# A change to a kernel

A Trainium2 kernel in raw Bass. Each change is traced through the code before it is run; then its result is given, and at the end why.

## The inputs

From the reference program:

~~~python
D_MODEL = 2048
BATCH = 1
SEQ = 256
DEPTH = 2
HEAD_DIM = 128
FOX_HEADS = 8
DSA_HEADS = 8
MLA_HEADS = 8
BRANCH_WIDTH = FOX_HEADS * HEAD_DIM
N_BRANCH = 3
IDX_HEADS = 16
IDX_DIM = 64
TOPK_MAX = 256
Q_LORA = 512
KV_LORA = 512
QK_NOPE = 128
QK_ROPE = 64
V_DIM = 128
ROPE_THETA = 10000.0
BLOCK = 128
EPS = 1e-6
IN_SPLITS = (
    BRANCH_WIDTH, BRANCH_WIDTH, BRANCH_WIDTH, FOX_HEADS,
    BRANCH_WIDTH, BRANCH_WIDTH, BRANCH_WIDTH,
    IDX_HEADS * IDX_DIM, IDX_DIM, IDX_HEADS,
    Q_LORA, KV_LORA, QK_ROPE,
    N_BRANCH * BRANCH_WIDTH,
    N_BRANCH * D_MODEL,
)
D_IN = sum(IN_SPLITS)
kernel_name = 'hybrid_gated_fox_dsa_mla'
_drawn_inputs = setup_inputs
def setup_inputs(seed: int = 0) -> dict:
    key = jax.random.key(seed)
    ks = jax.random.split(key, 12)
    nrm = jax.random.normal
    f32 = jnp.float32
    return {
        'x': nrm(ks[0], (BATCH, SEQ, D_MODEL), f32),
        'norm_g': 1.0 + 0.02 * nrm(ks[1], (DEPTH, D_MODEL), f32),
        'w_in': nrm(ks[2], (DEPTH, D_MODEL, D_IN), f32) * D_MODEL ** -0.5,
        'forget_b': 3.0 + 0.5 * nrm(ks[3], (DEPTH, FOX_HEADS), f32),
        'q_norm_g': 1.0 + 0.02 * nrm(ks[4], (DEPTH, Q_LORA), f32),
        'w_q_up': nrm(ks[5], (DEPTH, Q_LORA, MLA_HEADS * (QK_NOPE + QK_ROPE)), f32) * Q_LORA ** -0.5,
        'kv_norm_g': 1.0 + 0.02 * nrm(ks[6], (DEPTH, KV_LORA), f32),
        'w_kv_up': nrm(ks[7], (DEPTH, KV_LORA, MLA_HEADS * (QK_NOPE + V_DIM)), f32) * KV_LORA ** -0.5,
        'w_branch': nrm(ks[8], (DEPTH, N_BRANCH, BRANCH_WIDTH, D_MODEL), f32) * BRANCH_WIDTH ** -0.5,
        'w_out': nrm(ks[9], (DEPTH, D_MODEL, D_MODEL), f32) * D_MODEL ** -0.5,
        'final_norm_g': 1.0 + 0.02 * nrm(ks[10], (D_MODEL,), f32),
    }
def setup_inputs(seed=0):
    import zlib
    import numpy as np
    out = dict(_drawn_inputs(seed))
    spreads = {}
    factors = {'norm_g': 3.964, 'q_norm_g': 8.0, 'kv_norm_g': 8.0, 'final_norm_g': 2.866}
    for name, (base, spread) in spreads.items():
        noise = np.random.default_rng([zlib.crc32(name.encode()), seed]).standard_normal(out[name].shape)
        drawn = base * np.exp(spread * noise) if base else spread * noise
        out[name] = __import__('jax').numpy.asarray(drawn.astype(out[name].dtype))
    for name, factor in factors.items():
        out[name] = (out[name] * factor).astype(out[name].dtype)
    return out
~~~

## The kernel

This version passes the check below. Parts that the changes do not touch are left out, as marked.

~~~python
from contextlib import ExitStack
import numpy as np
import concourse.bass as bass
from concourse import mybir
F32 = mybir.dt.float32
F32R = mybir.dt.float32r
ALU = mybir.AluOpType
ACT = mybir.ActivationFunctionType
AX_X = mybir.AxisListType.X
P = 128
SEQ, D, DEPTH = 256, 2048, 2
TT = SEQ // P
KT = D // P
HEADS, HD = 8, 128
BW = HEADS * HD
IDX_HEADS, IDX_DIM = 16, 64
N_SEL = min(256, SEQ // 4)
LORA, ROPE = 512, 64
LT = LORA // P
QW = HD + ROPE
# ... lines 21 to 23 left out
SCALE = HD ** -0.5
MLA_SCALE = QW ** -0.5
IDX_SCALE = (IDX_HEADS * IDX_DIM) ** -0.5
C_FQ, C_FG = 0, 3 * BW
C_DQ = C_FG + HEADS
C_IQ = C_DQ + 3 * BW
C_IK = C_IQ + IDX_HEADS * IDX_DIM
# ... lines 31 to 33 left out
C_KPE = C_CKV + LORA
# ... lines 35 to 37 left out
FOX, DSA, MLA = 0, 1, 2
CW = 512
QCW = 2 * QW
N_IK, N_IW, N_KPE, N_FG = 0, 64, 80, 144
NW = N_FG + HEADS
# ... lines 43 to 45 left out
B_IQ, B_NARROW, B_IQ1, B_DQ, B_DV = 0, 1, 2, 3, 7
# ... lines 47 to 56 left out
class Order:
    def __init__(self, events, credit=0):
        self.at = {e: i for i, e in enumerate(events)}
        self.layer, self.credit = len(events), credit
# ... lines 61 to 66 stand in the diff
    def __init__(self, engine, sem, layer):
        self.engine, self.sem, self.layer, self.n = engine, sem, layer, 0
    def __call__(self, l, ins):
        ins.then_inc(self.sem, 1)
        self.n += 1
        self.engine.wait_ge(self.sem, l * self.layer + self.n)
    def close(self):
        assert self.n == self.layer, (self.n, self.layer)
def head_pairs(branch):
# ... lines 76 to 89 stand in the diff
    return [("gate", branch, bank)] + [(m, branch, c) for m in ("merge", "proj") for c in range(bank, 4, 2)]
FREED = [
    Order([("v", DSA, 0)] + branch_chunks(DSA, 0) + [("gate", MLA, 0), ("q", 1), ("q", 3), ("k", 1), ("k", 3)]
          + branch_chunks(MLA, 0)[1:] + [("v", FOX, 0)] + branch_chunks(FOX, 0)[:-2]),
# ... lines 94 to 96 left out
ROWS = [
    Order([("iq", 0), ("iq", 1), ("qk", DSA, 0), ("qk", DSA, 2), ("code", 0), ("q", 0), ("q", 2), ("k", 0),
           ("k", 2), ("qk", FOX, 0), ("qk", FOX, 2)]),
    Order([("narrow",), ("qk", DSA, 1), ("qk", DSA, 3), ("code", 1), ("q", 1), ("q", 3), ("k", 1), ("k", 3),
           ("qk", FOX, 1), ("qk", FOX, 3)]),
# ... lines 102 to 114 stand in the diff
            return ctx.enter_context(nc.sbuf_tensor(name, shape, dt))
        def sem(name):
            return ctx.enter_context(nc.semaphore(name))
        raw = sb("raw", [P, RING, 2 * CW])
        w_hi = sb("w_hi", [P, RING, 2 * CW], F32R)
        w_lo = sb("w_lo", [P, RING, 2 * CW], F32R)
        h_hi = sb("h_hi", [P, KT, SEQ], F32R)
        h_lo = sb("h_lo", [P, KT, SEQ], F32R)
        o_hi = sb("o_hi", [P, HEADS, SEQ], F32R)
# ... lines 124 to 130 stand in the diff
        iqT = th[:, 0, :].rearrange("p (b t) -> p b t", b=8)
        ev = sb("ev", [P, TT, CW])
        nat = sb("nat", [P, 2, TT, CW])
        ikT = sb("ikT", [P, SEQ])
# ... lines 135 to 142 left out
        iw = sb("iw", [P, TT, IDX_HEADS])
        lf = sb("lf", [P, 4, TT, HEADS])
        cumq = sb("cumq", [P, TT, HEADS])
        cumT = sb("cumT", [P, SEQ])
        peak = sb("peak", [P, 2, 2, TT])
        sums = sb("sums", [P, 2, TT])
# ... lines 149 to 154 stand in the diff
        mask = sb("mask", [P, TW])
        ones = sb("ones", [P, P])
        nsel = sb("nsel", [HEADS, HEADS, P])
        g_h = sb("g_h", [P, KT])
        g_c = sb("g_c", [P, 2 * LT])
        fb = sb("fb", [P, HEADS])
        fin_g = gs[:, :, :].rearrange("p a n -> p (a n)")
        ident, tri, diag = sq[:, 0, :], sq[:, 1, :], sq[:, 2, :]
        G = ctx.enter_context(nc.psum_tensor("G", [P, 2, TT, CW], F32))
        X = ctx.enter_context(nc.psum_tensor("X", [P, 2, CW], F32))
# ... lines 165 to 167 left out
        raw_ready = [sem(f"raw_ready{i}") for i in range(RING)]
        hi_ready = sem("hi_ready")
        unit_split = sem("unit_split")
        unit_done = sem("unit_done")
        freed = [sem("freed0"), sem("freed1")]
# ... lines 173 to 183 stand in the diff
        nope_ready = sem("nope_ready")
        index_used = sem("index_used")
        fabs_ready, flog_ready, logf_ready = sem("fabs_ready"), sem("flog_ready"), sem("logf_ready")
        peak_ready, prob_ready = sem("peak_ready"), sem("prob_ready")
        pv_done, og_ready, ot_done, ot_hi, ot_used = (sem(n) for n in ("pv_done", "og_ready", "ot_done", "ot_hi",
# ... lines 189 to 195 stand in the diff
        fin_in, out_ready, out_stored = sem("fin_in"), sem("out_ready"), sem("out_stored")
        block = ctx.enter_context(nc.Block())
        x_v = x.rearrange("a (t p) d -> p (a t) d", p=P)
        o_v = out.rearrange("a (t p) d -> p (a t) d", p=P)
        TILES = ((0, P), (P, TW))
        @block.sync
        def _(sp):
            def load(l, b, src, width=CW):
                for p in range(UNITS):
                    sp.wait_ge(unit_split, l * U_LAYER + (UNITS * b + p + 1))
                    sp.dma_start(raw[:, p % RING, 0:2 * width], src[p]).then_inc(raw_ready[p % RING], 16)
            def load_wide(l, first, end):
# ... lines 208 to 222 stand in the diff
                load(l, B_IQ, w_wide[l, 0])
                load(l, B_NARROW, w_narrow[l], NW)
# ... lines 225 to 230 stand in the diff
                sp.wait_ge(x_parked, 16 * l + 16)
                sp.dma_start(xy[:, :, :], x_park).then_inc(x_back, 16)
                load_wide(l, B_OUT + 1, BODIES)
            sp.wait_ge(x_chunk, CHUNKS * DEPTH + 1)
            sp.dma_start(fin_g, final_norm_g.unsqueeze(0).broadcast_to([P, D])).then_inc(fin_in, 16)
            for c in range(CHUNKS):
                at = slice(c * CW, (c + 1) * CW)
                sp.wait_ge(out_ready, c + 1)
                sp.dma_start(o_v[:, :, at], xy[:, :, at]).then_inc(out_stored, 16)
            sp.wait_ge(out_stored, 16 * CHUNKS)
        @block.tensor
        def _(pe):
            def fill(l, event):
                pe.wait_ge(x_used, X_FILLS.before(l, event) + X_CREDIT)
            def units(l, b, width, plan, hi, lo):
                for p in range(UNITS):
                    ks, bank, start, stop, before = plan(p)
# ... lines 248 to 250 left out
                    for i, k in enumerate(ks):
                        for t in range(TT):
                            dst = G[:, bank, t, 0:width]
                            at = slice(t * P, (t + 1) * P)
# ... lines 255 to 279 left out
            def transposes(l, event, blocks):
                i = parity(event)
                pe.wait_ge(rows_ready[i], ROWS[i].after(l, event))
# ... lines 283 to 295 left out
            def scores(l, branch, pair):
                fill(l, ("scores", branch, pair))
                for e in range(2):
                    h = 2 * pair + e
                    for t, (a, z) in enumerate(TILES):
                        at, keys, dst = slice(t * P, (t + 1) * P), slice(0, (t + 1) * P), X[:, e, a:z]
# ... lines 302 to 308 left out
            def turn_probs(l, branch, pair):
                pe.wait_ge(prob_ready, PAIRS.after(l, (branch, pair)))
# ... lines 311 to 315 left out
            def values(l, branch, pair):
                pe.wait_ge(x_used, X_FILLS.after(l, ("probs", branch, pair)) + X_CREDIT)
# ... lines 318 to 323 left out
            def turn_heads(l, branch, pair):
                pe.wait_ge(og_ready, PAIRS.after(l, (branch, pair)))
# ... lines 326 to 330 left out
            def attend(l, b, branch, first=0):
# ... lines 332 to 356 left out
                    b += 1
                pe.wait_ge(ot_used, PAIRS.after(l, (branch, 3)) + 1)
                for c in (0, 2):
                    for p in proj_units(l, b + c // 2, branch, c):
# ... lines 361 to 389 stand in the diff
                    pass
                transposes(l, ("iq", 0), 4)
                for p in w_in_units(l, B_IQ1, 1, None):
# ... lines 393 to 398 stand in the diff
                        pe.matmul(X[:, 0, HEADS:2 * HEADS], ones[:, :], lf[:, 3, 0, :], start=True, stop=False)
                        pe.matmul(X[:, 0, HEADS:2 * HEADS], tri, lf[:, 3, 1, :], start=False, stop=True)
                        pe.matmul(X[0:HEADS, 1, 0:P], lf[:, 3, 0, :], tri, start=True, stop=True)
                        pe.matmul(X[0:HEADS, 1, P:SEQ], lf[:, 3, 0, :], ones[:, :], start=True, stop=False)
# ... lines 403 to 420 left out
                pe.wait_ge(x_used, X_FILLS.after(l, ("code", 1)) + X_CREDIT)
# ... lines 422 to 439 left out
                for c in range(CHUNKS):
                    before = (x_chunk, CHUNKS * l + (CHUNKS + c - 1)) if c > 1 else out_of(l, c, "proj", FOX, 2 + c)
                    for p in w_in_units(l, B_OUT + c, c % 2, before):
                        if c == 0 and p == 3:
# ... lines 444 to 449 stand in the diff
            def units(l, b, width=CW):
                for p in range(UNITS):
                    act.wait_ge(raw_ready[p % RING], l * (16 * LOADS_LAYER) + 16 * (2 * b + p // RING + 1))
                    act.wait_ge(unit_done, l * U_LAYER + (UNITS * b + p + 1))
                    act.copy(w_hi[:, p % RING, 0:2 * width], raw[:, p % RING, 0:2 * width]).then_inc(hi_ready, 1)
                    yield p
            def chunk_in(l, b, p=UNITS - 1):
                act.wait_ge(unit_done, l * U_LAYER + (UNITS * b + p + 1 + RING))
            def filled(l, event):
                act.wait_ge(x_done, X_FILLS.after(l, event))
            def gate(l, b, branch, c):
# ... lines 461 to 471 stand in the diff
                for e in range(2):
                    for t, (a, z) in enumerate(TILES):
                        last = act.activation(prob[:, e, a:z], prob[:, e, a:z], ACT.Exp, scale=scale,
                                              bias=peak[:, 1, e, t:t + 1], accum_out=sums[:, e, t:t + 1])
                last.then_inc(prob_ready, 1)
            def take_probs(l, branch, pair):
                filled(l, ("probs", branch, pair))
                act.copy(probT[:, :, :], X[:, :, 0:TW]).then_inc(x_used, 1)
# ... lines 480 to 488 stand in the diff
                for t in range(TT):
                    last = act.copy(nat[:, j % 2, t, 0:2 * HD].rearrange("p (e d) -> p e d", e=2), src[:, t, :, 0, :])
                last.then_inc(rows_ready[j % 2], 1)
                for t in range(TT):
                    last = act.copy(vv[:, t, 2 * j * HD:2 * (j + 1) * HD].rearrange("p (e d) -> p e d", e=2),
                                    src[:, t, :, 1, :])
                last.then_inc(freed[1 - j % 2], 1)
            def take_keys(l, j):
                filled(l, ("k", j))
                act.copy(qkT[:, 1, 2 * j:2 * j + 2, :], X[:, 0, :].rearrange("p (e t) -> p e t", e=2))\
                   .then_inc(x_used, 1)
# ... lines 500 to 505 left out
            def take_queries(l, j):
                filled(l, ("q", j))
                act.copy(qkT[:, 0, 2 * j:2 * j + 2, :], X[:, 0, :].rearrange("p (e t) -> p e t", e=2))
                act.copy(qrT[:, j, :], X[:, 1, 0:SEQ]).then_inc(x_used, 1)
            def take_four(l, event, dst):
                filled(l, event)
                act.copy(dst, X[:, :, :].rearrange("p a (h t) -> p (a h) t", h=2)).then_inc(x_used, 1)
# ... lines 513 to 550 left out
            def root(l, event):
                act.wait_ge(var_ready, NORMS.after(l, event))
                link(l, act.activation(ms[:, 2, :], ms[:, 1, :], ACT.Ln))
                act.activation(ms[:, 3, :], ms[:, 2, :], ACT.Exp, scale=-0.5).then_inc(root_ready, 1)
            def take_upper(l, event, hi, g=None):
# ... lines 556 to 558 left out
                else:
                    for j in range(4):
                        last = act.activation(hi[:, j, :], XT[:, j * SEQ:(j + 1) * SEQ], ACT.Copy,
                                              scale=g[:, j:j + 1])
                last.then_inc(hi_taken, 1)
            def take_x(l, g):
                take_upper(l, ("x", g), h_hi[:, 4 * g:4 * g + 4, :], g_h[:, 4 * g:4 * g + 4])
# ... lines 566 to 591 stand in the diff
                    if p == 1:
                        take_four(l, ("iq", 0), iqT[:, 0:4, :])
                    if p == 3:
                        act.wait_ge(fabs_ready, l + 1)
                        link(l, act.activation(lf[:, 2, :, :], lf[:, 1, :, :], ACT.Exp, scale=-1.0))
                        act.activation(lf[:, 2, :, :], lf[:, 2, :, :], ACT.Ln, bias=1.0).then_inc(flog_ready, 1)
                    if p == 5:
                        filled(l, ("narrow",))
                        act.copy(ikT[:, :], X[:, 0, 0:SEQ])
                        act.copy(kpT[:, :], X[:, 0, SEQ:2 * SEQ]).then_inc(x_used, 1)
                for b in range(B_DQ, B_DG):
                    n = b - B_DQ - 1
                    for p in units(l, b):
                        if b == B_DV + 1 and p == 1:
                            take_values(l, b - 1, 0)
                        if 0 <= n < 4 and (p == 2 or p == 7):
# ... lines 608 to 610 left out
                            act.activation(prob[:, :, :], X[:, :, 0:TW], ACT.Relu).then_inc(x_used, 1)
# ... lines 612 to 619 left out
                for i, b in enumerate((B_CKV, B_MG0)):
                    for p in units(l, b):
                        if p == 1:
# ... lines 623 to 627 left out
                            last.then_inc(squared, 1)
# ... lines 629 to 650 left out
                        take_keys(l, 1)
                attend(l, B_MG1, MLA, first=1)
                for b in range(B_FQ, B_FG):
                    n = b - B_FQ - 1
# ... lines 655 to 661 stand in the diff
                            take_four(l, ("qk", FOX, n), qkT[:, n // 2, 4 * (n % 2):4 * (n % 2) + 4, :])
                attend(l, B_FG, FOX)
                for c in range(CHUNKS):
# ... lines 665 to 674 stand in the diff
            act.activation(ms[:, 3, :], ms[:, 2, :], ACT.Exp, scale=-0.5).then_inc(root_ready, 1)
        @block.vector
        def _(dve):
            link = Links(dve, dve_link, DVE_LINKS)
# ... lines 679 to 687 left out
            def filled(l, event):
                dve.wait_ge(x_done, X_FILLS.after(l, event))
            def rotate(l, t1, src, dst, table, heads, dim):
                half = dim // 2
                for t in range(TT):
                    cos = table[:, 0, t, :].unsqueeze(1).broadcast_to([P, heads, dim])
                    dve.tensor_tensor(t1[:, t], src[:, t], cos, ALU.mult)
                    sin = table[:, 1, t, :].unsqueeze(1).broadcast_to([P, heads, dim])
                    dve.tensor_tensor(dst[:, t, :, 0:half], src[:, t, :, half:dim], sin[:, :, 0:half], ALU.mult)
                    last = dve.tensor_tensor(dst[:, t, :, half:dim], src[:, t, :, 0:half], sin[:, :, half:dim],
                                             ALU.mult)
                return last
            def rotate_chunk(l, b, bank, i, table, heads, dim):
                chunk_in(l, b)
                src = G[:, bank, :, :].rearrange("p t (h d) -> p t h d", h=heads)
                t1 = ev[:, :, :].rearrange("p t (h d) -> p t h d", h=heads)
                dst = nat[:, i, :, :].rearrange("p t (h d) -> p t h d", h=heads)
                link(l, rotate(l, t1, src, dst, table, heads, dim))
                dve.tensor_tensor(nat[:, i, :, :], nat[:, i, :, :], ev[:, :, :], ALU.add).then_inc(rows_ready[i], 1)
            def norm_factor(l, event, width):
# ... lines 708 to 713 stand in the diff
                dve.wait_ge(root_ready, NORMS.after(l, event))
                link(l, dve.tensor_tensor(ms[:, 4, :], ms[:, 3, :], ms[:, 3, :], ALU.mult))
# ... lines 716 to 721 stand in the diff
                if g is None:
                    last = dve.tensor_tensor(lo, X[:, :, :].rearrange("p a (h t) -> p (a h) t", h=2),
                                             hi.bitcast(F32), ALU.subtract)
# ... lines 725 to 729 left out
                last.then_inc(x_used, 1)
            def gate(l, branch, c):
                dve.wait_ge(tanh_ready, TANHS.after(l, ("gate", branch, c)))
                dve.scalar_tensor_tensor(out=gs[:, :, c * CW:(c + 1) * CW], in0=ev[:, :, :], scalar=1.0,
                                         in1=G[:, c, :, :], op0=ALU.add, op1=ALU.mult).then_inc(freed[c], 1)
            def logits(l, branch, pair):
# ... lines 736 to 747 left out
                last.then_inc(x_used, 1)
                dve.wait_ge(x_used, X_FILLS.after(l, ("scores", branch, pair)) + X_CREDIT)
                for t, (a, z) in enumerate(TILES):
                    last = dve.tensor_reduce(peak[:, 0, :, t], prob[:, :, a:z], AX_X, ALU.max)
                link(l, last)
                scale = MLA_SCALE if branch == MLA else SCALE
                dve.tensor_scalar(peak[:, 1, :, :], peak[:, 0, :, :], -scale, None, ALU.mult).then_inc(peak_ready, 1)
# ... lines 755 to 761 stand in the diff
                    for t in range(TT):
                        last = dve.scalar_tensor_tensor(out=og[:, e, t, :], in0=PV[:, e, t, :],
                                                        scalar=rinv[:, e, t:t + 1], in1=gs[:, t, h],
                                                        op0=ALU.mult, op1=ALU.mult)
                last.then_inc(og_ready, 1)
            def rest_of_heads(l, branch, pair):
                dve.wait_ge(ot_hi, PAIRS.after(l, (branch, pair)))
                at = slice(2 * pair, 2 * pair + 2)
                dve.tensor_tensor(o_lo[:, at, :], OT[:, :, :], o_hi[:, at, :].bitcast(F32), ALU.subtract)\
                   .then_inc(ot_used, 1)
            def project(l, b, branch, c):
# ... lines 773 to 775 left out
                at = slice(c * CW, (c + 1) * CW)
# ... lines 777 to 783 left out
                last.then_inc(y_chunk if branch == FOX else freed[c % 2], 1)
            def rest_of_x(l, g):
                at = slice(4 * g, 4 * g + 4)
                take_lower(l, ("x", g), h_hi[:, at, :], h_lo[:, at, :], g_h[:, at])
            def rest_of_y(l, g):
                at = slice(4 * g, 4 * g + 4)
                take_lower(l, ("y", g), h_hi[:, at, :], h_lo[:, at, :])
            def add_out(l, c):
# ... lines 792 to 802 stand in the diff
                        if branch == DSA and c == 0 and p == 2:
                            link(l, dve.tensor_scalar(dbias[:, :], score[:, :], TAKEN / 1.5, NEG, ALU.is_gt, ALU.mult))
                            link(l, dve.tensor_tensor(dbias[:, :], dbias[:, :], mask[:, :], ALU.add))
# ... lines 806 to 831 left out
            def latent_q(l, b, j):
                dve.wait_ge(nope_ready, l * 4 + (j + 1))
                chunk_in(l, b, 2 * j + 1)
                src = G[:, 1 - j % 2, :, 0:QCW].rearrange("p t (e d) -> p t e d", e=2)[:, :, :, HD:QW]
                dst = nat[:, j % 2, :, 2 * HD:3 * HD].rearrange("p t (e d) -> p t e d", e=2)
                t1 = ev[:, :, 0:HD].rearrange("p t (e d) -> p t e d", e=2)
                if j:
                    dve.wait_ge(rows_ready[(j - 1) % 2], ROWS[(j - 1) % 2].after(l, ("q", j - 1)))
                else:
                    dve.wait_ge(freed[0], FREED[0].after(l, ("gate", MLA, 0)))
                rotate(l, t1, src, dst, rp64, 2, ROPE).then_inc(freed[1 - j % 2], 1)
                dve.wait_ge(freed[1 - j % 2], FREED[1 - j % 2].after(l, ("q", j)))
                dve.tensor_tensor(nat[:, j % 2, :, 2 * HD:3 * HD], nat[:, j % 2, :, 2 * HD:3 * HD], ev[:, :, 0:HD],
                                  ALU.add).then_inc(rows_ready[j % 2], 1)
            dve.sem_inc(unit_split, RING)
            dve.sem_inc(x_used, X_CREDIT)
            for free in (ot_used, index_used, y_chunk):
# ... lines 849 to 855 stand in the diff
            dve.wait_ge(mask_ready, 1)
# ... lines 857 to 892 stand in the diff
                            last = dve.tensor_tensor(dup[:, t, :, 0, :], dup[:, t, :, 0, :], t1[:, t], ALU.add)
                        last.then_inc(rows_ready[1], 1)
                    if p == 2:
                        link(l, dve.tensor_scalar(lf[:, 1, :, :], lf[:, 0, :, :], -1.0, None, ALU.mult))
# ... lines 897 to 903 left out
                    if p == 7:
# ... lines 905 to 907 left out
                        dve.tensor_scalar(cumT[0:HEADS, :], X[0:HEADS, 1, 0:SEQ], 1 / SCALE, None, ALU.mult)\
                           .then_inc(x_used, 1)
                for b in range(B_DQ, B_DG):
                    n = b - B_DQ - 1
                    for p in units(l, b):
                        if b == B_DV + 1:
# ... lines 914 to 918 left out
                            link(l, last)
                            dve.sem_inc(waited, 1)
                            for t, (a, z) in enumerate(TILES):
# ... lines 922 to 930 stand in the diff
                            for e in range(2):
                                for t, (a, z) in enumerate(TILES):
                                    w = iw[:, t, 2 * pair + e:2 * pair + e + 1]
# ... lines 934 to 942 left out
                            dve.wait_ge(index_used, INDEX_PAIRS.after(l, ("index", pair)) + 1)
# ... lines 944 to 947 left out
                for i, b in enumerate((B_CKV, B_MG0)):
                    for p in units(l, b):
                        if p == 2:
                            norm_factor(l, ("code", i), LORA)
                        if p == 4:
# ... lines 953 to 956 left out
                            last.then_inc(rows_ready[i], 1)
                        if p == 7:
                            at = slice(LT * i, LT * (i + 1))
# ... lines 960 to 974 left out
                for c in range(CHUNKS):
                    for p in units(l, B_OUT + c):
                        if c == 0 and p == 1:
                            project(l, B_OUT - 1, FOX, 3)
                        if c == 0 and (p == 2 or p == 5):
                            rest_of_y(l, 2 + p // 5)
                        if c and p == 1:
# ... lines 982 to 987 stand in the diff
            dve.wait_ge(fin_in, 16)
            for c in range(CHUNKS):
# ... lines 990 to 995 stand in the diff
            newton(DEPTH, ("x",))
            for c in range(CHUNKS):
                at = slice(c * CW, (c + 1) * CW)
# ... lines 999 to 1003 left out
def weight_units(w_in, w_q_up, w_kv_up, w_branch, w_out):
# ... lines 1005 to 1017 left out
    narrow = np.concatenate([cols(C_IK, N_KPE), cols(C_KPE, ROPE), cols(C_FG, HEADS)], 2)
# ... lines 1019 to 1028 left out
def kernel(**inputs):
    import concourse.bacc as bacc
    from concourse.bass_utils import run_bass_kernel_spmd
    nc = bacc.Bacc("TRN2", target_bir_lowering=False, num_devices=1)
    r = np.arange(P)
    square = np.stack([r[:, None] == r[None, :], r[:, None] <= r[None, :],
                       np.where(r[:, None] < r[None, :], NEG, 0.0)], 1).astype(np.float32)
# ... lines 1036 to 1043 stand in the diff
    out = nc.dram_tensor("out", (1, SEQ, D), F32, kind="ExternalOutput").ap()
    build(nc, out=out, **args)
    r = run_bass_kernel_spmd(nc, [{f"in_{n}": a for n, a in given.items()}], core_ids=[0])
    return r.results[0]["out"]
~~~

## The check

Each version is built for the chip and then run in the instruction-level simulator with its race detector on. The run must end, and the outputs must be finite and agree with the reference within bounds. A version can fail by a data race, a semaphore race, a deadlock, NaN or inf, wrong values, a read of memory that it has not written, or a refusal by the build. The simulator fills memory that was never written with NaN and refuses most reads of bytes that still belong to an earlier tile.

## Change 1, to the kernel above

~~~diff
--- before.py
+++ after.py
@@ -61,6 +61,9 @@
         assert len(self.at) == len(events)
     def after(self, l, event):
         return l * self.layer + (self.at[event] + 1 + self.credit)
+    def after_last(self, l, event):
+        assert self.at[event] + self.credit >= self.layer
+        return l * self.layer + (self.at[event] + 1 + self.credit - self.layer)
     def before(self, l, event):
         return l * self.layer + (self.at[event] + self.credit)
 class Links:
@@ -76,14 +79,15 @@
     return [(branch, pair) for pair in range(HEADS // 2)]
 def attention_fills(branch, pair):
     return [("scores", branch, pair), ("probs", branch, pair)]
+AHEAD = 2
 X_FILLS = Order(
-    [("x", g) for g in range(4)] + [("iq", 0), ("narrow",), ("cum",), ("iq", 1)]
+    [("x", g) for g in range(AHEAD, 4)] + [("iq", 0), ("narrow",), ("cum",), ("iq", 1)]
     + [e for b in range(4) for e in (("index", 2 * b), ("qk", DSA, b), ("index", 2 * b + 1))]
     + [e for p in range(4) for e in attention_fills(DSA, p)]
     + [("code", 0), ("code", 1)] + [("q", j) for j in range(4)] + [("k", j) for j in range(3)]
     + [("scores", MLA, 0), ("k", 3), ("probs", MLA, 0)] + [e for p in range(1, 4) for e in attention_fills(MLA, p)]
     + [("qk", FOX, b) for b in range(4)] + [e for p in range(4) for e in attention_fills(FOX, p)]
-    + [("y", g) for g in range(4)])
+    + [("y", g) for g in range(4)] + [("x", g) for g in range(AHEAD)], credit=AHEAD)
 X_CREDIT = 1
 PAIRS = Order(head_pairs(DSA) + head_pairs(MLA) + head_pairs(FOX))
 def branch_chunks(branch, bank):
@@ -102,13 +106,15 @@
 ]
 CHUNKS = 4
 NORMS = Order([("x",), ("code", 0), ("code", 1)])
-HALVED = Order([("x", g) for g in range(4)] + [("code", 0), ("code", 1)] + [("y", g) for g in range(4)])
+HALVED = Order([("x", g) for g in range(AHEAD, 4)] + [("code", 0), ("code", 1)] + [("y", g) for g in range(4)]
+               + [("x", g) for g in range(AHEAD)], credit=AHEAD)
 TANHS = Order([("gate", b, c) for b in (DSA, MLA, FOX) for c in range(2)])
 INDEX_PAIRS = Order([("index", i) for i in range(IDX_HEADS // 2)])
-ACT_LINKS, DVE_LINKS = 4, 97
+ACT_LINKS, DVE_LINKS = 4, 102
 def parity(event):
     return next(i for i in range(2) if event in ROWS[i].at)
-def build(nc, x, norm_g, w_wide, w_narrow, w_qup, forget_b, q_norm_g, kv_norm_g, final_norm_g, rope128, rope64, square, negsel, out):
+def build(nc, x, norms_g, w_wide, w_narrow, w_qup, forget_b, q_norm_g, kv_norm_g, final_norm_g, rope128,
+          rope64, square, negsel, out):
     x_park = nc.dram_tensor("x_park", (P, TT, D), F32).ap()
     with ExitStack() as ctx:
         def sb(name, shape, dt=F32):
@@ -124,7 +130,6 @@
         o_lo = sb("o_lo", [P, HEADS, SEQ], F32R)
         xy = sb("xy", [P, TT, D])
         qkT = sb("qkT", [P, 2, HEADS, SEQ])
-        xs = qkT[:, :, :, :].rearrange("p a h t -> p a (h t)")
         vv = sb("vv", [P, TT, BW])
         gs = sb("gs", [P, TT, BW])
         th = sb("th", [P, TT, D])
@@ -149,6 +154,9 @@
         rinv = sb("rinv", [P, 2, TT])
         sqp = sb("sqp", [P, TT, CHUNKS])
         ms = sb("ms", [P, 8, TT])
+        xf = sb("xf", [P, 3, TT])
+        rx128 = sb("rx128", [P, 2, TT, HD])
+        rx64 = sb("rx64", [P, 2, TT, IDX_DIM])
         rp128 = sb("rp128", [P, 2, TT, HD])
         rp64 = sb("rp64", [P, 2, TT, IDX_DIM])
         sq = sb("sq", [P, 3, P])
@@ -173,11 +181,11 @@
         rows_ready = [sem("rows_ready0"), sem("rows_ready1")]
         x_done = sem("x_done")
         x_used = sem("x_used")
-        xs_ready = sem("xs_ready")
         y_chunk = sem("y_chunk")
         x_chunk = sem("x_chunk")
         hi_taken = sem("hi_taken")
         squared = sem("squared")
+        squared_chunk = sem("squared_chunk")
         var_ready = sem("var_ready")
         root_ready = sem("root_ready")
         tanh_ready = sem("tanh_ready")
@@ -189,7 +197,8 @@
                                                                        "ot_used"))
         x_load = [sem(f"x_load{c}") for c in range(CHUNKS)]
         x_back, x_parked = sem("x_back"), sem("x_parked")
-        consts_in, params_in = sem("consts_in"), sem("params_in")
+        square_in, consts_in = sem("square_in"), sem("consts_in")
+        norm_in, params_in = sem("norm_in"), sem("params_in")
         mask_ready = sem("mask_ready")
         waited = sem("waited")
         act_link, dve_link = sem("act_link"), sem("dve_link")
@@ -208,15 +217,12 @@
                 skipped = first - WIDE.index(first)
                 with sp.Fori(first, end) as b:
                     load(l, b, w_wide[l, b - skipped])
-            for c in range(CHUNKS):
+            sp.dma_start(sq[:, :, :], square).then_inc(square_in, 16)
+            for c in range(AHEAD):
                 sp.dma_start(xy[:, :, c * CW:(c + 1) * CW], x_v[:, :, c * CW:(c + 1) * CW]).then_inc(x_load[c], 16)
-            sp.dma_start(rp128[:, :, :, :], rope128).then_inc(consts_in, 16)
-            sp.dma_start(rp64[:, :, :, :], rope64).then_inc(consts_in, 16)
-            sp.dma_start(sq[:, :, :], square).then_inc(consts_in, 16)
-            sp.dma_start(nsel[:, :, :], negsel).then_inc(consts_in, 16)
+            sp.dma_start(g_h[:, :], norms_g[0]).then_inc(norm_in, 16)
             with sp.Fori(0, DEPTH) as l:
                 sp.wait_ge(y_chunk, CHUNKS * l + 1)
-                sp.dma_start(g_h[:, :], norm_g[l]).then_inc(params_in, 16)
                 sp.dma_start(g_c[:, 0:LT], q_norm_g[l]).then_inc(params_in, 16)
                 sp.dma_start(g_c[:, LT:2 * LT], kv_norm_g[l]).then_inc(params_in, 16)
                 sp.dma_start(fb[:, :], forget_b[l].unsqueeze(0).broadcast_to([P, HEADS])).then_inc(params_in, 16)
@@ -225,6 +231,8 @@
                 sp.wait_ge(x_chunk, CHUNKS * l + CHUNKS)
                 sp.dma_start(x_park, xy[:, :, :]).then_inc(x_parked, 16)
                 load_wide(l, B_IQ1, B_QUP)
+                sp.wait_ge(x_used, X_FILLS.after(l, ("x", CHUNKS - 1)) + X_CREDIT)
+                sp.dma_start(g_h[:, :], norms_g[l + 1]).then_inc(norm_in, 16)
                 load(l, B_QUP, w_qup[l], QCW)
                 load_wide(l, B_KVUP, B_OUT + 1)
                 sp.wait_ge(x_done, X_FILLS.after(l, ("y", 3)))
@@ -361,29 +369,29 @@
                         if branch == FOX and c and p in (1, 4, 7):
                             turn_four(l, "y", p // 3)
             def turn_four(l, name, g):
-                if name == "x":
-                    src = xs
-                    pe.wait_ge(xs_ready, CHUNKS * l + (g + 1))
+                if name == "y":
+                    pe.wait_ge(y_chunk, CHUNKS * l + (g + 2))
                 else:
-                    src = xy
-                    pe.wait_ge(y_chunk, CHUNKS * l + (g + 2))
+                    ahead = CHUNKS if g < AHEAD else 0
+                    pe.wait_ge(x_chunk, CHUNKS * l + (ahead + g + 1))
                 fill(l, (name, g))
                 for j in range(4):
                     for t in range(TT):
                         k = 4 * g + j
                         mm = pe.transpose(XT[:, j * SEQ + t * P:j * SEQ + (t + 1) * P],
-                                          src[:, t, k * P:(k + 1) * P], ident)
+                                          xy[:, t, k * P:(k + 1) * P], ident)
                 mm.then_inc(x_done, 1)
             def halves(l, name):
                 pe.wait_ge(x_used, X_FILLS.after(l, (name, 3)) + X_CREDIT)
             pe.sem_inc(unit_done, RING)
-            pe.wait_ge(consts_in, 64)
+            pe.wait_ge(square_in, 16)
+            for g in range(AHEAD):
+                turn_four(-1, "x", g)
             with pe.Fori(0, DEPTH) as l:
-                turn_four(l, "x", 0)
-                turn_four(l, "x", 1)
+                turn_four(l, "x", 2)
                 for p in w_in_units(l, B_IQ, 1, None):
-                    if p == 1 or p == 3:
-                        turn_four(l, "x", p // 2 + 2)
+                    if p == 2:
+                        turn_four(l, "x", 3)
                     if p == 5:
                         halves(l, "x")
                 for p in w_in_units(l, B_NARROW, 0, None, NW):
@@ -393,6 +401,7 @@
                     if p == 3:
                         transposes(l, ("narrow",), 2)
                     if p == 6:
+                        pe.wait_ge(consts_in, 48)
                         pe.wait_ge(logf_ready, l + 1)
                         fill(l, ("cum",))
                         pe.matmul(X[:, 0, 0:HEADS], tri, lf[:, 3, 0, :], start=True, stop=True)
@@ -444,6 +453,8 @@
                             turn_four(l, "y", 3)
                         if c == 0 and p == 5:
                             halves(l, "y")
+                        if c == CHUNKS - 1 and (p == 2 or p == 5):
+                            turn_four(l, "x", p // 3)
         @block.scalar
         def _(act):
             link = Links(act, act_link, ACT_LINKS)
@@ -461,11 +472,15 @@
                 chunk_in(l, b)
                 if c:
                     act.wait_ge(freed[0], FREED[0].after(l, ("gate", branch, 0)))
-                act.activation(ev[:, :, :], G[:, c, :, :], ACT.Tanh, scale=0.5).then_inc(tanh_ready, 1)
+                for t in range(TT):
+                    last = act.activation(ev[:, t, :], G[:, c, t, :], ACT.Tanh, scale=xf[:, 1, t:t + 1])
+                last.then_inc(tanh_ready, 1)
             def merge(l, b, c):
                 chunk_in(l, b)
-                act.activation(th[:, :, c * CW:(c + 1) * CW], G[:, c % 2, :, :], ACT.Tanh, scale=0.5)\
-                   .then_inc(freed[c % 2], 1)
+                for t in range(TT):
+                    last = act.activation(th[:, t, c * CW:(c + 1) * CW], G[:, c % 2, t, :], ACT.Tanh,
+                                          scale=xf[:, 1, t:t + 1])
+                last.then_inc(freed[c % 2], 1)
             def softmax(l, branch, pair):
                 scale = MLA_SCALE if branch == MLA else SCALE
                 act.wait_ge(peak_ready, PAIRS.after(l, (branch, pair)))
@@ -480,9 +495,13 @@
             def take_heads(l, branch, pair):
                 act.wait_ge(ot_done, PAIRS.after(l, (branch, pair)))
                 act.copy(o_hi[:, 2 * pair:2 * pair + 2, :], OT[:, :, :]).then_inc(ot_hi, 1)
+            def scaled(dst, bank):
+                for t in range(TT):
+                    last = act.activation(dst[:, t, :], G[:, bank, t, :], ACT.Copy, scale=xf[:, 0, t:t + 1])
+                return last
             def take_values(l, b, bank):
                 chunk_in(l, b)
-                act.copy(vv[:, :, bank * CW:(bank + 1) * CW], G[:, bank, :, :]).then_inc(freed[bank], 1)
+                scaled(vv[:, :, bank * CW:(bank + 1) * CW], bank).then_inc(freed[bank], 1)
             def latent_kv(l, b, j):
                 chunk_in(l, b, 2 * j + 1)
                 src = G[:, 1 - j % 2, :, :].rearrange("p t (e c d) -> p t e c d", e=2, c=2)
@@ -566,26 +585,30 @@
             def take_y(l, g):
                 take_upper(l, ("y", g), h_hi[:, 4 * g:4 * g + 4, :])
             def squares(l, c):
-                act.wait_ge(x_chunk, CHUNKS * l + (c + 1))
                 for t in range(TT):
                     last = act.activation(th[:, t, c * CW:(c + 1) * CW], xy[:, t, c * CW:(c + 1) * CW], ACT.Square,
                                           accum_out=sqp[:, t, c:c + 1])
-                if c == CHUNKS - 1:
-                    last.then_inc(squared, 1)
-            for c in range(CHUNKS - 1):
-                squares(0, c)
+                return last
+            for c in range(AHEAD, CHUNKS):
+                act.dma_start(xy[:, :, c * CW:(c + 1) * CW], x_v[:, :, c * CW:(c + 1) * CW]).then_inc(x_load[c], 16)
+            act.dma_start(rp128[:, :, :, :], rope128).then_inc(consts_in, 16)
+            act.dma_start(rp64[:, :, :, :], rope64).then_inc(consts_in, 16)
+            act.dma_start(nsel[:, :, :], negsel).then_inc(consts_in, 16)
+            act.wait_ge(norm_in, 16)
+            for g in range(AHEAD):
+                take_x(-1, g)
             with act.Fori(0, DEPTH) as l:
-                squares(l, CHUNKS - 1)
                 for p in units(l, B_IQ):
-                    if p == 0:
+                    if p == 0 or p == 4:
+                        take_x(l, 2 + p // 4)
+                    if p == 2:
+                        act.wait_ge(x_chunk, CHUNKS * l + CHUNKS)
+                        squares(l, 0)
+                    if p == 3 or p == 5:
+                        squares(l, p // 2)
+                    if p == 6:
+                        squares(l, 3).then_inc(squared, 1)
                         root(l, ("x",))
-                        act.wait_ge(params_in, 64 * l + 64)
-                    if p == 2:
-                        take_x(l, 0)
-                    if p == 3:
-                        take_x(l, 1)
-                    if p == 5 or p == 7:
-                        take_x(l, p // 2)
                 for p in units(l, B_NARROW, NW):
                     pass
                 for p in units(l, B_IQ1):
@@ -655,7 +678,7 @@
                     for p in units(l, b):
                         if 0 <= n < 4 and p == 1:
                             chunk_in(l, b - 1)
-                            act.copy(nat[:, n % 2, :, :], G[:, n % 2, :, :]).then_inc(rows_ready[n % 2], 1)
+                            scaled(nat[:, n % 2, :, :], n % 2).then_inc(rows_ready[n % 2], 1)
                         if n == 4 and p == 1:
                             take_values(l, b - 1, 0)
                         if 0 <= n < 4 and p == 5:
@@ -665,10 +688,16 @@
                     for p in units(l, B_OUT + c):
                         if c == 0 and (p == 2 or p == 5):
                             take_y(l, 2 + p // 5)
-                        if c and p == 3:
-                            squares(l + 1, c - 1)
+                        if c == CHUNKS - 1 and (p == 4 or p == 7):
+                            if p == 4:
+                                act.wait_ge(norm_in, 16 * l + 32)
+                            take_x(l, p // 5)
                 link.close()
-            squares(DEPTH, CHUNKS - 1)
+            act.wait_ge(x_chunk, CHUNKS * DEPTH + CHUNKS - 1)
+            for c in range(CHUNKS - 1):
+                squares(DEPTH, c).then_inc(squared_chunk, 1)
+            act.wait_ge(x_chunk, CHUNKS * DEPTH + CHUNKS)
+            squares(DEPTH, CHUNKS - 1).then_inc(squared, 1)
             act.wait_ge(var_ready, NORMS.layer * DEPTH + 1)
             act.activation(ms[:, 2, :], ms[:, 1, :], ACT.Ln).then_inc(act_link, 1)
             act.wait_ge(act_link, ACT_LINKS * DEPTH + 1)
@@ -708,6 +737,8 @@
                 dve.wait_ge(squared, NORMS.after(l, event))
                 if event == ("x",):
                     link(l, dve.tensor_reduce(ms[:, 0, :], sqp[:, :, :], AX_X, ALU.add))
+                if event != ("x",):
+                    link(l, dve.tensor_tensor(ms[:, 0, :], ms[:, 0, :], xf[:, 2, :], ALU.mult))
                 dve.tensor_scalar(ms[:, 1, :], ms[:, 0, :], 1.0 / width, EPS, ALU.mult, ALU.add)\
                    .then_inc(var_ready, 1)
             def newton(l, event):
@@ -716,6 +747,8 @@
                 link(l, dve.tensor_tensor(ms[:, 5, :], ms[:, 4, :], ms[:, 1, :], ALU.mult))
                 link(l, dve.tensor_scalar(ms[:, 6, :], ms[:, 5, :], -0.5, 1.5, ALU.mult, ALU.add))
                 link(l, dve.tensor_tensor(ms[:, 7, :], ms[:, 3, :], ms[:, 6, :], ALU.mult))
+                if event != ("x",):
+                    link(l, dve.tensor_tensor(ms[:, 7, :], ms[:, 7, :], xf[:, 0, :], ALU.mult))
             def take_lower(l, event, hi, lo, g=None):
                 dve.wait_ge(hi_taken, HALVED.after(l, event))
                 filled(l, event)
@@ -755,7 +788,8 @@
             def gate_heads(l, branch, pair):
                 dve.wait_ge(prob_ready, PAIRS.after(l, (branch, pair)))
                 link(l, dve.reciprocal(rinv[:, :, :], sums[:, :, :]))
-                link(l, dve.tensor_scalar(rinv[:, :, :], rinv[:, :, :], 0.5, None, ALU.mult))
+                link(l, dve.tensor_tensor(rinv[:, :, :], rinv[:, :, :],
+                                          xf[:, 1, :].unsqueeze(1).broadcast_to([P, 2, TT]), ALU.mult))
                 dve.wait_ge(pv_done, PAIRS.after(l, (branch, pair)))
                 for e in range(2):
                     h = slice((2 * pair + e) * HD, (2 * pair + e + 1) * HD)
@@ -792,11 +826,15 @@
                 chunk_in(l, B_OUT + c)
                 at = slice(c * CW, (c + 1) * CW)
                 dve.tensor_tensor(xy[:, :, at], G[:, c % 2, :, :], xy[:, :, at], ALU.add).then_inc(x_chunk, 1)
-            def scale_x(l, g):
-                at = slice(g * CW, (g + 1) * CW)
-                for t in range(TT):
-                    last = dve.tensor_scalar(xs[:, t, at], xy[:, t, at], ms[:, 7, t:t + 1], None, ALU.mult)
-                last.then_inc(xs_ready, 1)
+            def spread_factor(l):
+                dve.tensor_scalar(xf[:, 0, :], ms[:, 7, :], 1.0, None, ALU.mult)
+                dve.tensor_scalar(xf[:, 1, :], ms[:, 7, :], 0.5, None, ALU.mult)
+                dve.tensor_tensor(xf[:, 2, :], ms[:, 7, :], ms[:, 7, :], ALU.mult)
+                dve.wait_ge(consts_in, 48)
+                for src, dst in ((rp128, rx128), (rp64, rx64)):
+                    for t in range(TT):
+                        last = dve.tensor_scalar(dst[:, :, t, :], src[:, :, t, :], ms[:, 7, t:t + 1], None, ALU.mult)
+                link(l, last)
             def attend(l, b, branch, first=0):
                 for c in range(first, 2):
                     for p in units(l, b):
@@ -849,7 +887,7 @@
                 dve.sem_inc(free, 1)
             dve.memset(ones[:, :], 1.0)
             dve.memset(ms[:, :, :], 1.0)
-            dve.wait_ge(consts_in, 64)
+            dve.wait_ge(square_in, 16)
             dve.tensor_scalar(mask[:, 0:P], diag, 1.0, None, ALU.mult)
             dve.tensor_scalar(mask[:, P:2 * P], diag, 0.0, None, ALU.mult)
             dve.tensor_scalar(mask[:, 2 * P:TW], diag, 1.0, None, ALU.mult).then_inc(mask_ready, 1)
@@ -857,36 +895,37 @@
             for c in range(CHUNKS):
                 dve.wait_ge(x_load[c], 16)
                 dve.sem_inc(x_chunk, 1)
+                if c == 1:
+                    dve.wait_ge(norm_in, 16)
+                    rest_of_x(-1, 0)
+            rest_of_x(-1, 1)
             with dve.Fori(0, DEPTH) as l:
-                norm_factor(l, ("x",), D)
                 for p in units(l, B_IQ):
-                    if p == 0:
+                    if p == 1 or p == 4:
+                        rest_of_x(l, 2 + p // 4)
+                    if p == 6:
+                        norm_factor(l, ("x",), D)
+                    if p == 7:
                         newton(l, ("x",))
-                        dve.wait_ge(params_in, 64 * l + 64)
-                        scale_x(l, 0)
-                        scale_x(l, 1)
-                    if p == 2:
-                        rest_of_x(l, 0)
-                    if p == 3:
-                        scale_x(l, 2)
-                        scale_x(l, 3)
-                        rest_of_x(l, 1)
-                    if p == 5 or p == 7:
-                        rest_of_x(l, p // 2)
+                        spread_factor(l)
                 for p in units(l, B_NARROW, NW):
                     if p == 1:
-                        rotate_chunk(l, B_IQ, 1, 0, rp64, 8, IDX_DIM)
+                        rotate_chunk(l, B_IQ, 1, 0, rx64, 8, IDX_DIM)
                 for p in units(l, B_IQ1):
                     if p == 1:
                         chunk_in(l, B_NARROW)
                         z = G[:, 0, :, :]
-                        dve.tensor_scalar(iw[:, :, :], z[:, :, N_IW:N_KPE], IDX_SCALE, None, ALU.mult)
-                        link(l, dve.tensor_tensor(lf[:, 0, :, :], z[:, :, N_FG:NW],
-                                                  fb[:, :].unsqueeze(1).broadcast_to([P, TT, HEADS]), ALU.add))
+                        dve.wait_ge(params_in, 48 * l + 48)
+                        for t in range(TT):
+                            factor = xf[:, 0, t:t + 1]
+                            dve.tensor_scalar(iw[:, t, :], z[:, t, N_IW:N_KPE], factor, IDX_SCALE, ALU.mult, ALU.mult)
+                            last = dve.scalar_tensor_tensor(out=lf[:, 0, t, :], in0=z[:, t, N_FG:NW], scalar=factor,
+                                                            in1=fb[:, :], op0=ALU.mult, op1=ALU.add)
+                        link(l, last)
                         src = z[:, :, 0:2 * N_KPE].rearrange("p t (e d) -> p t e d", e=2)[:, :, :, 0:ROPE]
                         dup = nat[:, 1, :, 0:2 * P].rearrange("p t (e c d) -> p t e c d", e=2, c=2)
                         t1 = ev[:, :, 0:P].rearrange("p t (e d) -> p t e d", e=2)
-                        link(l, rotate(l, t1, src, dup[:, :, :, 0, :], rp64, 2, ROPE))
+                        link(l, rotate(l, t1, src, dup[:, :, :, 0, :], rx64, 2, ROPE))
                         for t in range(TT):
                             dve.tensor_tensor(dup[:, t, :, 1, :], dup[:, t, :, 0, :], t1[:, t], ALU.add)
                         for t in range(TT):
@@ -922,9 +961,9 @@
                                 last = dve.match_replace(score[:, a:z], top8[:, t, :], score[:, a:z], TAKEN)
                             link(l, last)
                         if n < 0 and p == 1:
-                            rotate_chunk(l, b - 1, 1, 0, rp64, 8, IDX_DIM)
+                            rotate_chunk(l, b - 1, 1, 0, rx64, 8, IDX_DIM)
                         if 0 <= n < 4 and p == 1:
-                            rotate_chunk(l, b - 1, n % 2, n % 2, rp128, 4, HD)
+                            rotate_chunk(l, b - 1, n % 2, n % 2, rx128, 4, HD)
                         if 0 <= n < 4 and (p == 2 or p == 7):
                             pair = 2 * n + (p == 7)
                             dve.wait_ge(x_used, X_FILLS.after(l, ("index", pair)) + X_CREDIT)
@@ -982,6 +1021,10 @@
                             if c == 1:
                                 dve.wait_ge(x_back, 16 * l + 16)
                             add_out(l, c - 1)
+                        if c == CHUNKS - 1 and p == 4:
+                            dve.wait_ge(norm_in, 16 * l + 32)
+                            rest_of_x(l, 0)
+                rest_of_x(l, 1)
                 add_out(l, CHUNKS - 1)
                 link.close()
             link.n = 0
@@ -990,6 +1033,8 @@
                 at = slice(c * CW, (c + 1) * CW)
                 if c == CHUNKS - 1:
                     norm_factor(DEPTH, ("x",), D)
+                else:
+                    dve.wait_ge(squared_chunk, c + 1)
                 last = dve.tensor_tensor(xy[:, :, at], xy[:, :, at],
                                          fin_g[:, at].unsqueeze(1).broadcast_to([P, TT, CW]), ALU.mult)
             link(DEPTH, last)
@@ -1036,8 +1081,9 @@
     negsel = -np.repeat(np.eye(HEADS, dtype=np.float32)[:, :, None], P, 2)
     given = {n: np.ascontiguousarray(inputs[n]) for n in _INS}
     given.update(weight_units(*(given.pop(n) for n in ("w_in", "w_q_up", "w_kv_up", "w_branch", "w_out"))))
-    for n in ("norm_g", "q_norm_g", "kv_norm_g"):
-        given[n] = np.ascontiguousarray(given[n].reshape(DEPTH, -1, P).transpose(0, 2, 1))
+    given["norms_g"] = np.concatenate([given.pop("norm_g"), given["final_norm_g"][None]], 0)
+    for n in ("norms_g", "q_norm_g", "kv_norm_g"):
+        given[n] = np.ascontiguousarray(given[n].reshape(len(given[n]), -1, P).transpose(0, 2, 1))
     given.update(rope128=rope_table(HD), rope64=rope_table(ROPE), square=square,
                  negsel=np.ascontiguousarray(negsel))
     args = {n: nc.dram_tensor(f"in_{n}", a.shape, F32, kind="ExternalInput").ap() for n, a in given.items()}
~~~

### Trace

1. Hunks in order.
- `Order.after_last` is new. `AHEAD = 2` moves `("x",0)` and `("x",1)` to the end of `X_FILLS` and `HALVED`, with credit 2. `DVE_LINKS` goes 97 to 102.
- `norm_g` becomes `norms_g`. `xs` and `xs_ready` go. `xf`, `rx128`, `rx64`, `squared_chunk`, `square_in` and `norm_in` arrive.
- SP loads `square`, two x chunks and `g_h`; later it reloads `g_h` from `norms_g[l + 1]`.
- PE transposes `xy` directly, groups 0 and 1 one layer ahead.
- ACT applies the norm factor in `gate`, `merge`, `scaled`; it issues five DMAs; `squares` and `take_x` move.
- DVE: `xf` enters `norm_factor`, `newton`, `gate_heads`; `spread_factor` replaces `scale_x`; rotations use `rx*`; the tail waits on `squared_chunk`.
- Host: `norms_g` is stacked, three rows.

2. Credit arithmetic. With N fills a layer, `("x",0)` sits at N-2, so `after(-1)` = -N+N-2+1+2 = 1, and `("x",1)` gives 2. `("x",2)` at l=0 gives 0+1+2 = 3. `before(-1,("x",0))` is 0, plus `X_CREDIT` is 1, which DVE supplies by `dve.sem_inc(x_used, X_CREDIT)`. `HALVED` has 10 events: `after(-1,x0)` = 1; `after(0,x0)` = 8+1+2 = 11, and `hi_taken` has seen 2+8 before it. `after_last` has no printed caller.

3. `x_chunk` in `turn_four`: g=0, l=-1 waits 1; g=1 waits 2; g=2, l=0 waits 3. At the end of layer 0, g=0 waits 0+4+0+1 = 5, which is `add_out(0,0)` at c=1, p=1. The final squares wait 8+3 = 11 (four loads, four, then three), then 12. The counts match.

4. Prologue deadlock? DVE raises `x_chunk` to 2, then waits `norm_in` 16 and runs `rest_of_x(-1, 0)`. PE needs `square_in` 16, `x_chunk` 1 and `x_used` 1, all available. ACT issues its DMAs, waits `norm_in`, and takes x0. DVE raises `x_used` to 2, PE turns x1, ACT takes it, and DVE proceeds to chunks 2 and 3. No cycle.

5. B_IQ. `raw_ready` counts two loads per slot per chunk and p reaches 7, so UNITS is 8 and RING 4. PE turns x2; ACT takes it at p=0; DVE finishes it at p=1; PE's p=2 fill of x3 needs that. ACT p=4 and DVE p=4 finish x3; PE's `halves` at p=5 waits on it. Unit 4 (k 8, 9) follows the x3 fill, which requires x2 used. At p=6 ACT squares chunk 3, DVE's `norm_factor` answers with `var_ready`, and ACT's `root` is already issued to wait; DVE's p=7 `newton` waits `root_ready`. Every wait precedes only what it does not need.

6. End of layer: does `take_x(l, 0)` overwrite `h_hi` k 0..3 that B_OUT+3 still reads as y? ACT's own `unit_done` wait at p=4 proves only unit 0 finished. But `take_x` waits `x_done` from transposes issued at PE p=2, after units 0 and 1 at least. The Trainium skill states that MATMULs start and complete in program order, so those reads are over. x1 writes k 4..7 (units 2, 3) behind p=5 transposes. The plan's k order is left out; natural order is what the y scheduling implies.

7. G bank 1: the removed `xs_ready` wait also held PE's B_IQ behind `add_out(l-1, 3)`. Now `turn_four(l,"x",2)` waits only `add_out(l-1,2)`, and `rest_of_x(l, 1)` precedes `add_out(l, CHUNKS - 1)`, so `x_used` does not cover it. Can unit 0 write G[:,1] while DVE reads it? Unit 0 needs `w_lo`, split by DVE in `units(l, B_IQ)`, issued after that `add_out`; VectorE's queue is strict FIFO, and the split's increment follows its completion. PE's wait lines (248 to 250) are left out, but it cannot read `w_lo` legitimately without such a wait. Closed on that.

8. `g_h` reuse. SP waits `x_used` after x3 of layer l, which DVE raises after `hi_taken`, so both readers are done. Waits 16 then `16 * l + 32` match one DMA at a time. `params_in` is now three DMAs, 48 per layer; DVE waits `48 * l + 48` before `fb`. ACT lost its own `params_in` wait, but its `g_c` use follows `var_ready` for code, raised by DVE after that wait.

9. Constants. PE waits `square_in` for `ident` and `consts_in` 48 before any later `nsel` use; `ones` comes before `logf_ready`. `spread_factor` waits `consts_in` 48 before reading `rp128` and `rp64`; `latent_q` reads `rp64` after that.

10. `xf`: ACT's first use follows `x_done` of iq0, whose transposes wait `rows_ready` raised after `link(l, last)`. The next overwrite follows `squared` from ACT, later than its layer's reads. `th`: squares write it after `x_chunk` 4l+4, past `project(FOX,3)`; the iqT write follows `var_ready`, hence the squares.

11. Mathematics. Gate: tanh(0.5·f·g'), then (1+tanh)·g', with 0.5·f folded into `rinv`. Merge: sigmoid of f·g'. v, FOX q/k: `scaled`. DSA q/k, index q/k, k rope: `rx*`. `iw` and forget logits carry the factor. Latents: mean square times f², result times f. Every printed linear output carries the factor once; latent rope rightly keeps `rp64`.

12. Links: `spread_factor` 1, code `norm_factor` 2, code `newton` 2 make 5, and 97+5 = 102. Lines 725 to 729 of `take_lower` are left out; a link there would upset the prologue, but nothing printed shows one.

13. Space: growth is 24+2048+1024 = 3096 bytes. Printed tensors, with RING 4, come to 189664 bytes before the change. Lines 135 to 142 are left out; sizing `kpT`, `qrT`, `prob`, `probT`, `og`, `score`, `dbias`, `top8` from use gives about 16448, so about 209208 of about 212800 after it. It fits on that estimate.

14. Tail: DVE's in-place scaling of `xy` chunks waits `squared_chunk` c+1, and PE's extra x0, x1 reads ended before `rest_of_x(1, 1)`. `norms_g[2]` exists, so the last reload is in bounds.

15. Weighing: no fault follows from the printed lines. The riskiest access is B_IQ's write of G bank 1 beside `add_out(l, CHUNKS - 1)`, closed by the DVE order of `add_out` before the next `units(l, B_IQ)` split. The forecast is a pass, with residual doubt over left-out wait lines.

Verdict before the run: it passes the check (chance of passing: 77 in 100).

### Result

The version passed the check.

## Why change 1 passed

A near version failed with a data race:

~~~text
RaceCondition: Single-core race (core 0)
WRITE(xy) without proper synchronization with prior op READ(xy) which is Activation instruction #1222, but this WRITE is only synchronized with Activation instructions through #1221.
Prior Instruction I-9852 : ACT Activation wait:S[x_chunk]>=11 out=[dt.float32@th_set:[[4096, 128], [1, 512]], dt.float32@sqp_set:[[8, 128], [1, 1]]] in=[dt.float32@xy_set:[[4096, 128], [1, 512]], 0, 1, 0] func=ActivationFunctionType.Square 
[cut]
~~~

From that version to this one:

~~~diff
--- before.py
+++ after.py
@@ -186,4 +186,5 @@
         hi_taken = sem("hi_taken")
         squared = sem("squared")
+        squared_chunk = sem("squared_chunk")
         var_ready = sem("var_ready")
         root_ready = sem("root_ready")
@@ -588,6 +589,5 @@
                     last = act.activation(th[:, t, c * CW:(c + 1) * CW], xy[:, t, c * CW:(c + 1) * CW], ACT.Square,
                                           accum_out=sqp[:, t, c:c + 1])
-                if c == CHUNKS - 1:
-                    last.then_inc(squared, 1)
+                return last
             for c in range(AHEAD, CHUNKS):
                 act.dma_start(xy[:, :, c * CW:(c + 1) * CW], x_v[:, :, c * CW:(c + 1) * CW]).then_inc(x_load[c], 16)
@@ -608,5 +608,5 @@
                         squares(l, p // 2)
                     if p == 6:
-                        squares(l, 3)
+                        squares(l, 3).then_inc(squared, 1)
                         root(l, ("x",))
                 for p in units(l, B_NARROW, NW):
@@ -696,7 +696,7 @@
             act.wait_ge(x_chunk, CHUNKS * DEPTH + CHUNKS - 1)
             for c in range(CHUNKS - 1):
-                squares(DEPTH, c)
+                squares(DEPTH, c).then_inc(squared_chunk, 1)
             act.wait_ge(x_chunk, CHUNKS * DEPTH + CHUNKS)
-            squares(DEPTH, CHUNKS - 1)
+            squares(DEPTH, CHUNKS - 1).then_inc(squared, 1)
             act.wait_ge(var_ready, NORMS.layer * DEPTH + 1)
             act.activation(ms[:, 2, :], ms[:, 1, :], ACT.Ln).then_inc(act_link, 1)
@@ -1034,4 +1034,6 @@
                 if c == CHUNKS - 1:
                     norm_factor(DEPTH, ("x",), D)
+                else:
+                    dve.wait_ge(squared_chunk, c + 1)
                 last = dve.tensor_tensor(xy[:, :, at], xy[:, :, at],
                                          fin_g[:, at].unsqueeze(1).broadcast_to([P, TT, CW]), ALU.mult)
~~~

The easiest place to break was the tail. Both engines now work on `xy` there: ACT squares it chunk by chunk after the layer loop, and DVE multiplies it in place by `fin_g`. Each DVE write must be ordered after the ACT reads of that chunk.

In the near version, `squares(DEPTH, c)` for c = 0, 1, 2 raised no semaphore, and DVE waited only `fin_in` before those chunks. SP issues that load after `x_chunk` 9, which says nothing about ACT's `squares(DEPTH, c)`. The message names the unprotected read: a `Square` waiting `x_chunk>=11`, which is `CHUNKS * DEPTH + CHUNKS - 1`, hence likely chunk 0, t = 0. The writer is cut from the message; likely it is the `fin_g` multiply.

Here `squares(DEPTH, c).then_inc(squared_chunk, 1)` counts 1, 2, 3, and `dve.wait_ge(squared_chunk, c + 1)` precedes the writes of chunks 0 to 2. Chunk 3 goes through `norm_factor(DEPTH, ("x",), D)`, which waits `squared` at 7 (3 a layer, then 1).

The kernel before the change had no such wait. Its `squares(l + 1, c - 1)` ran at p = 3 inside ACT's unit loop, ahead of later `hi_ready` increments that chunk 3's matmuls needed, so `add_out(l, CHUNKS - 1)` likely ordered them. The rule, that an engine's read must be synchronized with another engine's later write, comes from the message.

The trace in hindsight. The forecast was right. Step 14 decided it: it quotes the wait that the near version lacked, though without counting its increments. Step 14 is too wide in "scaling of xy chunks waits `squared_chunk` c+1": that holds for c = 0 to 2; chunk 3 waits `squared` at 7, and `squared_chunk` ends at 3. Step 15 ranked G bank 1 as riskiest; the near run broke in the tail instead. Step 7 rests on left-out lines: it guesses that PE writes nothing to G before the `w_lo` split. Steps 6 (k order) and 13 (16448 bytes) also rest on guesses; 189664, 3096 and 209208 recount correctly. The pass settles these doubts, and that of step 12 on hidden links, for the build and simulator only; a chip was not run.

To carry over. When reads of a buffer move out of a loop whose semaphores ordered them, check that each later in-place write by another engine is ordered after the last read of that same chunk, for example by a wait on an increment from that read or from a later compute instruction of the reading engine.
